# A change to a kernel

A Trainium2 kernel in Tile. Each change is traced through the code before it is run; then its result is given, and at the end why.

## The inputs

From the reference program:

~~~python
D_MODEL = 1024
BATCH = 1
SEQ = 512
DEPTH = 1
DEC_BATCH = 1
DEC_SEQ = 1024
PAST_LEN = 128
HEAD_DIM = 64
N_HEADS_DIL = 8
DIL_WIDTH = N_HEADS_DIL * HEAD_DIM
N_HEADS_GLA = 4
GLA_DK = 64
GLA_DV = 128
GLA_KEY_WIDTH = N_HEADS_GLA * GLA_DK
GLA_WIDTH = N_HEADS_GLA * GLA_DV
GLA_RANK = 16
GLA_TAU = 16.0
GLA_CHUNK = 64
DILATED_PATTERNS = ((128, 1), (512, 4), (2048, 16))
ROT_DIM = HEAD_DIM // 4
ROPE_THETA = 500000.0
D_FF = ((8 * D_MODEL // 3 + 255) // 256) * 256
EPS = 1e-6
NEG_INF = -1e30
PROJ_SPLITS = (DIL_WIDTH, DIL_WIDTH, DIL_WIDTH, GLA_KEY_WIDTH, GLA_KEY_WIDTH, GLA_WIDTH, GLA_WIDTH, 2 * GLA_RANK)
PROJ_WIDTH = sum(PROJ_SPLITS)
PROJ_OFFSETS = tuple(int(o) for o in np.cumsum(PROJ_SPLITS)[:-1])
kernel_name = "hybrid_gla_dilated_encoder"
_drawn_inputs = setup_inputs
def setup_inputs(seed: int = 0) -> dict:
    key = jax.random.key(seed)
    ks = jax.random.split(key, 16)
    f32 = jnp.float32
    nrm = lambda k, shape, scale: jax.random.normal(k, shape, f32) * scale
    gain = lambda k, n: jnp.ones((DEPTH, n), f32) + nrm(k, (DEPTH, n), 0.02)
    return {
        "x_prompt": nrm(ks[0], (BATCH, SEQ, D_MODEL), 1.0),
        "x_sample": nrm(ks[1], (DEC_BATCH, DEC_SEQ, D_MODEL), 1.0),
        "g_mix": gain(ks[2], D_MODEL),
        "w_in": nrm(ks[3], (DEPTH, D_MODEL, PROJ_WIDTH), D_MODEL ** -0.5),
        "w_gate_f": nrm(ks[4], (DEPTH, GLA_RANK, GLA_KEY_WIDTH), GLA_RANK ** -0.5),
        "b_gate_f": nrm(ks[5], (DEPTH, GLA_KEY_WIDTH), 0.1),
        "w_gate_b": nrm(ks[6], (DEPTH, GLA_RANK, GLA_KEY_WIDTH), GLA_RANK ** -0.5),
        "b_gate_b": nrm(ks[7], (DEPTH, GLA_KEY_WIDTH), 0.1),
        "g_gla": gain(ks[8], GLA_DV),
        "w_out": nrm(ks[9], (DEPTH, D_MODEL, D_MODEL), D_MODEL ** -0.5),
        "g_ffn": gain(ks[10], D_MODEL),
        "w_ffn_gate": nrm(ks[11], (DEPTH, D_MODEL, D_FF), D_MODEL ** -0.5),
        "w_ffn_up": nrm(ks[12], (DEPTH, D_MODEL, D_FF), D_MODEL ** -0.5),
        "w_ffn_down": nrm(ks[13], (DEPTH, D_FF, D_MODEL), D_FF ** -0.5),
        "g_final": jnp.ones((D_MODEL,), f32) + nrm(ks[14], (D_MODEL,), 0.02),
    }
def setup_inputs(seed=0):
    import zlib
    import numpy as np
    out = dict(_drawn_inputs(seed))
    spreads = {}
    factors = {'g_mix': 3.054,
     'b_gate_f': 3.951,
     'b_gate_b': 4.172,
     'g_gla': 6.339,
     'g_ffn': 4.206,
     'g_final': 2.873}
    for name, (base, spread) in spreads.items():
        noise = np.random.default_rng([zlib.crc32(name.encode()), seed]).standard_normal(out[name].shape)
        drawn = base * np.exp(spread * noise) if base else spread * noise
        out[name] = __import__('jax').numpy.asarray(drawn.astype(out[name].dtype))
    for name, factor in factors.items():
        out[name] = (out[name] * factor).astype(out[name].dtype)
    return out
~~~

## The kernel

This version passes the check below.

~~~python
from contextlib import ExitStack
from collections import deque
import numpy as np
import concourse.bass as bass
from concourse import mybir
from concourse.masks import make_identity
F32 = mybir.dt.float32
R32 = mybir.dt.float32r
I32 = mybir.dt.int32
AF = mybir.ActivationFunctionType
ALU = mybir.AluOpType
D = 1024
EPS = 1e-6
SEQS = [(0, 1024), (1024, 512)]
PSUM = bass.MemoryType.PSUM
def f32(ap):
    return ap.bitcast(F32)
def pa_phase(tc, x, w_in, g_mix, w_z, b_z, g_gla, c_bias, c_rope, c_tri, c_msk, catT, bcs, ident):
    nc = tc.nc
    st = ExitStack()
    E = st.enter_context
    sr = ExitStack()
    ER = sr.enter_context
    cst = E(tc.tile_pool(name="pa_c", bufs=1))
    hp = ER(tc.tile_pool(name="pa_h", bufs=8, side="right"))
    wp = ER(tc.tile_pool(name="pa_w", bufs=11, side="right"))
    rp = E(tc.tile_pool(name="pa_raw", bufs=3))
    dp = ER(tc.tile_pool(name="pa_d", bufs=1, side="right"))
    gp = E(tc.tile_pool(name="pa_g", bufs=1))
    tp = E(tc.tile_pool(name="pa_t", bufs=2))
    sp = E(tc.tile_pool(name="pa_s", bufs=3))
    pp = E(tc.tile_pool(name="pa_p", bufs=2))
    sm = E(tc.tile_pool(name="pa_sm", bufs=4))
    pj = E(tc.tile_pool(name="ps_pj", bufs=2, space=PSUM))
    psc = E(tc.tile_pool(name="ps_sc", bufs=2, space=PSUM))
    ptr = E(tc.tile_pool(name="ps_tr", bufs=2, space=PSUM))
    pv_ = E(tc.tile_pool(name="ps_pv", bufs=1, space=PSUM))
    pgl = E(tc.tile_pool(name="ps_gl", bufs=1, space=PSUM))
    V, A, G, PE = nc.vector, nc.scalar, nc.gpsimd, nc.tensor
    mh = cst.tile([128, 1], F32, name="mh")
    one = cst.tile([128, 1], F32, name="one")
    gm = cst.tile([128, 8], F32, name="gm")
    gg = cst.tile([128, 1], F32, name="gg")
    bias = cst.tile([128, 1920], F32, name="bias")
    rope = cst.tile([128, 8, 32], F32, name="rope")
    msk = cst.tile([128, 128], I32, name="msk")
    tri = cst.tile([128, 258], R32, name="tri")
    bz = cst.tile([128, 512], F32, name="bz")
    wz = cst.tile([128, 512], R32, name="wz")
    rstd = cst.tile([128, 12], F32, name="rstd")
    rstd8 = cst.tile([128, 12], F32, name="rstd8")
    V.memset(mh, -0.5)
    V.memset(one, 1.0)
    A.preload_act_table_set("natural_log_exp_and_others")
    def load_consts():
        nc.sync.dma_start(gg, g_gla)
        nc.sync.dma_start(rope, c_rope)
        nc.sync.dma_start(msk, c_msk)
        r = rp.tile([128, 512], F32, tag="raw", name="triraw")
        nc.sync.dma_start(r[:, :258], c_tri)
        A.copy(tri, r[:, :258])
        nc.sync.dma_start(bz, b_z.partition_broadcast(128))
        r = rp.tile([128, 512], F32, tag="raw", name="wzraw")
        V.memset(r, 0.0)
        for i in range(4):
            for d in range(2):
                dst = r[32 * i + 16 * d:32 * i + 16 * d + 16].rearrange("p (h d c) -> p h d c", d=2, c=64)
                nc.sync.dma_start(dst[:, :, d], w_z[d].rearrange("p (h c) -> p h c", c=64))
        A.copy(wz, r)
        V.tensor_tensor(wz[64:128], r[64:128], f32(wz)[64:128], op=ALU.subtract)
        nc.sync.dma_start(bias, c_bias)
    now = [0]
    tasks = {}
    def later(n, fn):
        tasks.setdefault(now[0] + n, []).append(fn)
    hh, hl, xin = {}, {}, {}
    def x_load(s, t):
        T = SEQS[s][0] // 128 + t
        xr = sp.tile([128, D], F32, tag="sc", name="xr")
        nc.sync.dma_start(xr, x[T * 128:(T + 1) * 128, :])
        xin[s, t] = xr
    def x_prep(s, t):
        T = SEQS[s][0] // 128 + t
        xr = xin.pop((s, t))
        h = hp.tile([128, 8, 128], R32, tag="hh", name="hh")
        l = hp.tile([128, 8, 128], R32, tag="hl", name="hl")
        hh[s, t], hl[s, t] = h, l
        for j in range(2):
            p = psc.tile([128, 4, 128], F32, tag="sc", name="pxt")
            for k in range(4):
                PE.transpose(p[:, k, :], xr[:, (4 * j + k) * 128:(4 * j + k + 1) * 128], ident)
            js = slice(4 * j, 4 * j + 4)
            A.copy(h[:, js], p)
            V.tensor_tensor(l[:, js], p, f32(h[:, js]), op=ALU.subtract)
        ss = sm.tile([128, 1], F32, tag="ss", name="ss")
        A.activation(xr, xr, AF.Square, accum_out=ss)
        ms = sm.tile([128, 1], F32, tag="ms", name="ms")
        G.tensor_scalar(ms, ss, 1.0 / D, EPS, op0=ALU.mult, op1=ALU.add)
        G.tensor_tensor(rstd[:, T:T + 1], ms, mh, op=ALU.pow)
        G.tensor_scalar(rstd8[:, T:T + 1], rstd[:, T:T + 1], 0.125, 1.0, op0=ALU.mult, op1=ALU.mult)
    W = {}
    def load_w(s, g, k, r=None):
        n = 416 if g == 0 else 384
        if r is None:
            r = rp.tile([128, 512], F32, tag="raw", name="wraw")
        nc.sync.dma_start(r[:, :n], w_in[g][:, k, :])
        h = wp.tile([128, 416], R32, tag="wh", name="wh")
        l = wp.tile([128, 416], R32, tag="wl", name="wl")
        A.activation(h[:, :n], r[:, :n], AF.Copy, scale=gm[:, k:k + 1])
        V.scalar_tensor_tensor(l[:, :n], r[:, :n], gm[:, k:k + 1], f32(h)[:, :n], op0=ALU.mult, op1=ALU.subtract)
        W[s, g, k] = (h, l)
    hs = {}
    def gates(s, t, ps):
        t0, S = SEQS[s]
        T = t0 // 128 + t
        g = tp.tile([128, 128], F32, tag="g32", bufs=1, name="g32")
        A.activation(g.rearrange("p (a b) -> p a b", a=4), ps[:, None, 384:416].to_broadcast([128, 4, 32]),
                     AF.Copy, scale=rstd[:, T:T + 1])
        bz_, bl_ = (pp, "pth"), (pp, "ptl")
        if s == 0 and t == 2:
            bz_, bl_ = (gp, "gqT"), (gp, "gat")
        if s == 0 and t == 3:
            bz_, bl_ = (gp, "gv"), (gp, "gr")
        def a():
            p = ptr.tile([128, 512], F32, tag="tr", name="ptr")
            PE.transpose(p[:, :128], g, ident)
            gs = tp.tile([128, 128], R32, tag="gs", bufs=1, name="gs")
            A.copy(gs, p[:, :128])
            for r in (32, 96):
                V.tensor_tensor(gs[r:r + 32], p[r:r + 32, :128], f32(gs)[r:r + 32], op=ALU.subtract)
            later(2, lambda: b(gs))
        def b(gs):
            zt = bz_[0].tile([128, 2, 512], F32, tag=bz_[1], name="zt")
            z, m = zt[:, 0], zt[:, 1]
            at = bl_[0].tile([128, 2, 512], R32, tag=bl_[1], name="lat")
            ah, al = at[:, 0], at[:, 1]
            p = ptr.tile([128, 512], F32, tag="tr", name="ptr")
            PE.matmul(p, lhsT=gs, rhs=wz, start=True, stop=True)
            V.tensor_tensor(z, p, bz, op=ALU.add)
            V.tensor_scalar(m, z, 0.0, None, op0=ALU.min)
            V.scalar_tensor_tensor(z, m, 2.0, z, op0=ALU.mult, op1=ALU.subtract)
            A.activation(z, z, AF.Exp)
            A.activation(z, z, AF.Ln, bias=one)
            G.tensor_tensor(z, m, z, op=ALU.subtract)
            A.copy(ah, z)
            G.tensor_tensor(al, z, f32(ah), op=ALU.subtract)
            later(9 if s == 0 and t < 4 else 6, lambda: c(m, ah, al))
        def c(m, ah, al):
            p = ptr.tile([128, 512], F32, tag="tr", name="ptr")
            for d in range(2):
                v4 = lambda q: q.rearrange("p (h d c) -> p h d c", d=2, c=64)[:, :, d]
                PE.matmul(v4(p), lhsT=tri[:, 128 * d:128 * d + 128], rhs=v4(ah), start=True, stop=False)
                PE.matmul(v4(p), lhsT=tri[:, 128 * d:128 * d + 128], rhs=v4(al), start=False, stop=True)
            A.copy(m, p)
            nc.sync.dma_start(bcs[t0 + t * 128:t0 + t * 128 + 128, :], m)
            p = ptr.tile([128, 512], F32, tag="tr", name="ptr")
            for i, q in enumerate((ah, al)):
                PE.matmul(p[0:2], lhsT=tri[:, 256:258], rhs=q, start=(i == 0), stop=(i == 1))
            hr = rp.tile([128, 512], F32, tag="raw", name="hr")[0:2]
            V.tensor_copy(hr, p[0:2])
            nc.sync.dma_start(hs[s][2 * t:2 * t + 2], hr)
            if t == S // 128 - 1:
                later(4, lambda: rhos(s))
        later(1, a)
    rho = {}
    def rhos(s):
        n = SEQS[s][1] // 128
        r = gp.tile([128, 4, 16], F32, tag="rho", name="rho")
        p = ptr.tile([128, 512], F32, tag="tr", name="ptr")
        for h in range(4):
            PE.transpose(p[:, 16 * h:16 * h + 2 * n], hs[s][0:2 * n, 128 * h:128 * h + 128], ident[0:2 * n, 0:2 * n])
        p3 = p[:, 0:64].rearrange("p (h c) -> p h c", h=4)
        V.tensor_copy(r[:, :, :2 * n], p3[:, :, :2 * n])
        r4 = r.rearrange("p h (t c) -> p h t c", c=2)
        V.tensor_tensor(r4[:, :, :n - 1, 0], r4[:, :, :n - 1, 1], r4[:, :, 1:n, 0], op=ALU.add)
        A.activation(r4[:, :, :n - 1, 0], r4[:, :, :n - 1, 0], AF.Exp)
        rho[s] = r4[:, :, :, 0]
    dil = {}
    def d_new(s, g):
        qk = dp.tile([128, 4, 1024], R32, tag="qk", name="qk")
        kl = dp.tile([128, 2, 1024], R32, tag="kl", name="kl")
        v = dp.tile([128, 8, 2, 128], R32, tag="v", name="v")
        dil[s, g] = (qk, kl, v)
    def d_evac(s, g, t, ps):
        T = SEQS[s][0] // 128 + t
        qk, kl, v = dil[s, g]
        a = tp.tile([128, 4, 2, 64], F32, tag="qk32", name="qk32")
        A.activation(a, ps[:, :256].rearrange("p (a d) -> p a d", d=64)[:, :, None, :].to_broadcast([128, 4, 2, 64]),
                     AF.Copy, scale=rstd[:, T:T + 1])
        a = a.rearrange("p a b d -> p (a b) d")
        pv3 = ps[:, 256:384].rearrange("p (h d) -> p h d", d=64)
        A.activation(v[:, t, :, 0:64], pv3, AF.Copy, scale=rstd[:, T:T + 1])
        V.scalar_tensor_tensor(v[:, t, :, 64:128], pv3, rstd[:, T:T + 1], f32(v[:, t, :, 0:64]),
                               op0=ALU.mult, op1=ALU.subtract)
        x16 = a[:, :, 0:16]
        w = tp.tile([128, 8, 16], F32, tag="rw", bufs=1, name="rw")
        cs = rope[:, t, :]
        R = G if s == 0 and g == 0 else V
        R.tensor_tensor(w[:, :, 0:8], a[:, :, 8:16], cs[:, None, 16:24].to_broadcast([128, 8, 8]), op=ALU.mult)
        R.tensor_tensor(w[:, :, 8:16], a[:, :, 0:8], cs[:, None, 24:32].to_broadcast([128, 8, 8]), op=ALU.mult)
        R.tensor_tensor(x16, x16, cs[:, None, 0:16].to_broadcast([128, 8, 16]), op=ALU.mult)
        R.tensor_tensor(x16, x16, w, op=ALU.add)
        def tr():
            p = ptr.tile([128, 4, 128], F32, tag="tr", name="ptr")
            for i in range(4):
                PE.transpose(p[:, i, :], a[:, 2 * i:2 * i + 2, :].rearrange("p a b -> p (a b)"), ident)
            sl = slice(t * 128, t * 128 + 128)
            A.copy(qk[:, :, sl], p)
            V.tensor_tensor(kl[:, :, sl], p[:, 2:4], f32(qk[:, 2:4, sl]), op=ALU.subtract)
            V.tensor_tensor(qk[64:128, 0:2, sl], p[64:128, 0:2], f32(qk[64:128, 0:2, sl]), op=ALU.subtract)
        later(4, tr)
    def attend(s, g):
        t0, S = SEQS[s]
        n = S // 128
        qk, kl, v = dil[s, g]
        units = [(h, t) for h in range(2) for t in range(n)]
        N = len(units)
        scs, pt = {}, {}
        def sc_(j):
            h, t = units[j]
            qs = qk[:, h, t * 128:t * 128 + 128]
            sc = sp.tile([128, 1024], F32, tag="sc", name="sc")
            mx = sm.tile([128, 2], F32, tag="mx", name="mx")
            for c in range(S // 512):
                p = psc.tile([128, 512], F32, tag="sc", name="psc")
                cs = slice(512 * c, 512 * c + 512)
                PE.matmul(p, lhsT=qs, rhs=qk[:, 2 + h, cs], start=True, stop=False)
                PE.matmul(p, lhsT=qs, rhs=kl[:, h, cs], start=False, stop=True)
                o = 896 - 128 * t + 512 * c
                V.tensor_tensor_reduce(sc[:, cs], p, bias[:, o:o + 512], scale=1.0, scalar=-3e38,
                                       op0=ALU.add, op1=ALU.max, accum_out=mx[:, c:c + 1])
            nm = sm.tile([128, 1], F32, tag="nm", name="nm")
            if S > 512:
                V.tensor_scalar(nm, mx[:, 0:1], mx[:, 1:2], -0.125, op0=ALU.max, op1=ALU.mult)
            else:
                V.tensor_scalar(nm, mx[:, 0:1], -0.125, None, op0=ALU.mult)
            l = sm.tile([128, 1], F32, tag="l", name="l")
            A.activation(sc[:, :S], sc[:, :S], AF.Exp, bias=nm, scale=0.125, accum_out=l)
            rl = sm.tile([128, 1], F32, tag="rl", name="rl")
            V.reciprocal(rl, l)
            G.tensor_scalar(sc[:, :S], sc[:, :S], rl, 1.0, op0=ALU.mult, op1=ALU.mult)
            scs[j] = sc
        def tr_(j):
            sc = scs.pop(j)
            i = j % 2
            if i == 0:
                for jj in range(n // 4):
                    pt[j // 2, jj] = (pp.tile([128, 4, 256], R32, tag="pth", name="pth"),
                                      pp.tile([128, 4, 256], R32, tag="ptl", name="ptl"))
            for jj in range(n // 4):
                p = ptr.tile([128, 4, 128], F32, tag="tr", name="ptr")
                for k in range(4):
                    PE.transpose(p[:, k, :], sc[:, (4 * jj + k) * 128:(4 * jj + k) * 128 + 128], ident)
                a, b = pt[j // 2, jj]
                a = a[:, :, i * 128:i * 128 + 128]
                A.copy(a, p)
                V.tensor_tensor(b[:, :, i * 128:i * 128 + 128], p, f32(a), op=ALU.subtract)
        def pv(m):
            h, t = units[2 * m]
            head = 2 * (g // 2) + h
            p = pv_.tile([128, 256], F32, tag="pv", name="pv")
            for k in range(n):
                a, b = pt[m, k // 4]
                PE.matmul(p, lhsT=v[:, k, h, :], rhs=a[:, k % 4, :], start=(k == 0), stop=False)
                PE.matmul(p, lhsT=v[:, k, h, :], rhs=b[:, k % 4, :], start=False, stop=(k == n - 1))
            o = tp.tile([64, 256], F32, tag="oT", name="oT")
            A.copy(o, p[64:128])
            V.tensor_tensor(o, p[0:64], o, op=ALU.add)
            nc.sync.dma_start(catT[64 * head:64 * head + 64, t0 + 128 * t:t0 + 128 * t + 256], o)
        for j in range(N + 3):
            if j < N:
                sc_(j)
            if j >= 4 and j % 2 == 0:
                pv((j - 4) // 2)
            if 2 <= j < N + 2:
                tr_(j - 2)
            yield
    gl = {}
    def g_new(s, g):
        d = {}
        for nm in ("qT", "at", "v", "r", "S"):
            d[nm] = gp.tile([128, 8, 128], F32, tag="g" + nm, name="g" + nm)
        gl[s, g] = d
    e_t = {}
    def g_gate(s, g, t):
        t0 = SEQS[s][0]
        hd = g // 2
        e = tp.tile([128, 2, 2, 64], F32, tag="e", name="e")
        nc.sync.dma_start(e[:, 1], bcs[t0 + t * 128:t0 + t * 128 + 128, hd * 128:hd * 128 + 128]
                          .rearrange("t (d c) -> t d c", d=2))
        A.activation(e[:, 0], e[:, 1], AF.Exp)
        A.activation(e[:, 1], e[:, 1], AF.Exp, scale=-1.0)
        e_t[s, g, t] = e
    def g_evac(s, g, t, ps):
        t0, S = SEQS[s]
        T = t0 // 128 + t
        n = S // 128
        hd = g // 2
        d = gl[s, g]
        e = e_t.pop((s, g, t))
        qi = tp.tile([128, 2, 64], F32, tag="qi", name="qi")
        ki = tp.tile([128, 2, 64], F32, tag="ki", name="ki")
        V.scalar_tensor_tensor(qi, ps[:, None, 0:64].to_broadcast([128, 2, 64]), rstd8[:, T:T + 1], e[:, 0],
                               op0=ALU.mult, op1=ALU.mult)
        V.scalar_tensor_tensor(ki, ps[:, None, 64:128].to_broadcast([128, 2, 64]), rstd[:, T:T + 1], e[:, 1],
                               op0=ALU.mult, op1=ALU.mult)
        A.activation(d["v"][:, t], ps[:, 128:256], AF.Copy, scale=rstd[:, T:T + 1])
        A.activation(d["r"][:, t], ps[:, 256:384], AF.Copy, scale=rstd[:, T:T + 1])
        kT = tp.tile([128, 128], F32, tag="kT", name="kT")
        qT = d["qT"][:, t]
        def tr():
            p = ptr.tile([128, 512], F32, tag="tr", name="ptr")
            PE.transpose(p[:, 0:128], qi.rearrange("p a b -> p (a b)"), ident)
            PE.transpose(p[:, 128:256], ki.rearrange("p a b -> p (a b)"), ident)
            A.copy(qT, p[:, 0:128])
            V.tensor_copy(kT, p[:, 128:256])
            later(2, att)
        def att():
            p = pgl.tile([128, 512], F32, tag="gl", name="pgl")
            pb = ptr.tile([128, 512], F32, tag="tr", name="ptr")
            PE.matmul(p[:, 128:256], lhsT=ki.rearrange("p a b -> p (a b)"), rhs=d["v"][:, t], start=True, stop=True)
            PE.matmul(p[:, 0:128], lhsT=kT[0:64], rhs=qT[0:64], start=True, stop=True)
            PE.matmul(pb[:, 0:128], lhsT=kT[64:128], rhs=qT[64:128], start=True, stop=True)
            at = d["at"][:, t]
            Sx = d["S"]
            u = gp.tile([128, 8, 128], F32, tag="gu", name="gu") if t == 0 else d["u"]
            d["u"] = u
            r = rho.get(s)
            A.copy(u[64:128, t], p[64:128, 128:256])
            if t == 0:
                A.copy(u[0:64, 0], p[0:64, 128:256])
            else:
                V.scalar_tensor_tensor(u[0:64, t], u[0:64, t - 1], r[0:64, hd, t - 1:t], p[0:64, 128:256],
                                       op0=ALU.mult, op1=ALU.add)
                G.tensor_scalar(Sx[0:64, t], u[0:64, t - 1], r[0:64, hd, t - 1:t], 1.0, op0=ALU.mult, op1=ALU.mult)
            A.copy(at, p[:, 0:128])
            V.copy_predicated(at, msk, pb[:, 0:128])
        later(4, tr)
    def g_scan(s, g):
        n = SEQS[s][1] // 128
        hd = g // 2
        d = gl[s, g]
        u, Sx = d["u"], d["S"]
        r = rho[s]
        for t in range(n - 2, -1, -1):
            G.tensor_scalar(Sx[64:128, t], u[64:128, t + 1], r[64:128, hd, t:t + 1], 1.0, op0=ALU.mult, op1=ALU.mult)
            if t > 0:
                G.tensor_tensor(u[64:128, t], u[64:128, t], Sx[64:128, t], op=ALU.add)
    def g_silu(s, g, c):
        rr = gl[s, g]["r"][:, 4 * c:4 * c + 4].rearrange("p a b -> p (a b)")
        zt = pp.tile([128, 2, 512], F32, tag="pth", name="zt")
        z, m = zt[:, 0], zt[:, 1]
        V.tensor_scalar(m, rr, 0.0, None, op0=ALU.min)
        V.scalar_tensor_tensor(z, m, 2.0, rr, op0=ALU.mult, op1=ALU.subtract)
        A.activation(z, z, AF.Exp)
        A.activation(z, z, AF.Ln, bias=one)
        V.tensor_tensor(z, m, z, op=ALU.subtract)
        A.activation(z, z, AF.Exp)
        G.tensor_tensor(rr, rr, z, op=ALU.mult)
    def g_out(s, g, t):
        t0, S = SEQS[s]
        n = S // 128
        hd = g // 2
        d = gl[s, g]
        p = psc.tile([128, 512], F32, tag="sc", name="pgo")
        PE.matmul(p[:, 0:128], lhsT=d["at"][:, t], rhs=d["v"][:, t], start=True, stop=False)
        r0 = 64 if t == 0 else 0
        r1 = 64 if t == n - 1 else 128
        PE.matmul(p[:, 0:128], lhsT=d["qT"][r0:r1, t], rhs=d["S"][r0:r1, t], start=False, stop=True)
        sq = tp.tile([128, 128], F32, tag="gsq", bufs=3, name="gsq")
        ss = sm.tile([128, 1], F32, tag="ss", name="ss")
        A.activation(sq, p[:, 0:128], AF.Square, accum_out=ss)
        ms = sm.tile([128, 1], F32, tag="ms", name="ms")
        rs = sm.tile([128, 1], F32, tag="rs", name="rs")
        G.tensor_scalar(ms, ss, 1.0 / 128, EPS, op0=ALU.mult, op1=ALU.add)
        G.tensor_tensor(rs, ms, mh, op=ALU.pow)
        V.scalar_tensor_tensor(sq, p[:, 0:128], rs, d["r"][:, t], op0=ALU.mult, op1=ALU.mult)
        def tr():
            p = ptr.tile([128, 512], F32, tag="tr", name="ptr")
            PE.transpose(p[:, 0:128], sq, ident)
            o = tp.tile([128, 128], F32, tag="goT", name="goT")
            A.activation(o, p[:, 0:128], AF.Copy, scale=gg)
            nc.sync.dma_start(catT[512 + 128 * hd:512 + 128 * hd + 128, t0 + 128 * t:t0 + 128 * t + 128], o)
        later(2, tr)
    att = [None, 0.0, 0.0]
    def att_steps():
        if att[0] is None:
            return
        att[2] += att[1]
        while att[2] >= 1.0 and att[0] is not None:
            att[2] -= 1.0
            if next(att[0], "end") == "end":
                att[0] = None
    def att_drain():
        while att[0] is not None:
            if next(att[0], "end") == "end":
                att[0] = None
    def tick():
        for fn in tasks.pop(now[0], ()):
            fn()
        att_steps()
        now[0] += 1
    steps = [(s, g) for s in range(2) for g in range(8)]
    x_load(0, 0)
    nc.sync.dma_start(gm, g_mix)
    x_prep(0, 0)
    big = [pp.tile([128, 2, 512], F32, tag="pth", name="wraw2") for _ in range(2)]
    raws = [None, None, big[0][:, 0], big[0][:, 1], big[1][:, 0], big[1][:, 1], None, None]
    for k in range(8):
        load_w(0, 0, k, raws[k])
    x_load(0, 1)
    x_load(0, 2)
    load_consts()
    for si, (s, g) in enumerate(steps):
        t0, S = SEQS[s]
        n = S // 128
        cols = 416 if g == 0 else 384
        nxt = steps[si + 1] if si + 1 < len(steps) else None
        if g == 0:
            hs[s] = gp.tile([16, 512], F32, tag="hs", name="hs")
        if g % 2 == 0:
            d_new(s, g)
        else:
            g_new(s, g)
            g_gate(s, g, 0)
            N = 2 * n + 3
            q = 4 * n
            def start(s=s, g=g, N=N, q=q):
                att[0], att[1], att[2] = attend(s, g - 1), N / (q - 7.0), 0.0
            later(6, start)
        if g % 2 == 0 and si > 0:
            ps_, pg = steps[si - 1]
            m = SEQS[ps_][1] // 128
            later(7, lambda ps_=ps_, pg=pg: g_scan(ps_, pg))
            for c in range(m // 4 - 1, -1, -1):
                later(4, lambda ps_=ps_, pg=pg, c=c: g_silu(ps_, pg, c))
            sp_ = 3 if n == 8 and m == 8 else 2 if m == 4 else 1
            for i in range(m):
                later((10 if m == 8 else 9) + sp_ * i, lambda ps_=ps_, pg=pg, t=m - 1 - i: g_out(ps_, pg, t))
        def mm(ps, t, k):
            wh, wl = W[s, g, k]
            a, b = hh[s, t], hl[s, t]
            for i, (l_, r_) in enumerate(((a, wh), (a, wl), (b, wh))):
                PE.matmul(ps[:, :cols], lhsT=l_[:, k, :], rhs=r_[:, :cols],
                          start=(k == 0 and i == 0), stop=(k == 7 and i == 2))
        for t in range(n):
            ps = pj.tile([128, 512], F32, tag="pj", name="pj")
            if s == 0 and g == 0:
                if t + 3 < n:
                    x_load(0, t + 3)
            for qd in range(4):
                for k in (2 * qd, 2 * qd + 1):
                    mm(ps, t, k)
                if s == 0 and g == 0 and qd == 3 and t + 1 < n:
                    x_prep(0, t + 1)
                if qd == 3:
                    if g % 2 == 0:
                        if t == 0:
                            att_drain()
                        if g == 0:
                            gates(s, t, ps)
                        d_evac(s, g, t, ps)
                    else:
                        g_evac(s, g, t, ps)
                        if t + 1 < n:
                            g_gate(s, g, t + 1)
                tick()
                if nxt:
                    j = 4 * (t - (n - 2)) + qd
                    if t == n - 2 and qd >= 1:
                        load_w(*nxt, qd - 1)
                    elif t == n - 1 and qd >= 1:
                        load_w(*nxt, qd + 2)
            if s == 0 and g == 7:
                if 3 <= t < 7:
                    x_load(1, t - 3)
                if t >= 4:
                    x_prep(1, t - 4)
        if nxt:
            for k in (6, 7):
                load_w(*nxt, k)
    att_drain()
    sr.close()
    yield pj
    s, g = steps[-1]
    while tasks:
        tick()
        yield
    g_scan(s, g)
    g_silu(s, g, 0)
    yield
    yield
    for t in range(3, -1, -1):
        g_out(s, g, t)
        tick()
        yield
        tick()
        yield
    while tasks:
        tick()
        yield
    st.close()
NF = 22
NT = 12
def of_phase(tc, x, catT, w_out, g_ffn, wg, wu, wd, g_fin, y, ident, before):
    nc = tc.nc
    V, A, G, PE = nc.vector, nc.scalar, nc.gpsimd, nc.tensor
    pj = next(before)
    sx = ExitStack()
    so = ExitStack()
    xr_p = sx.enter_context(tc.tile_pool(name="of_xr", bufs=1, side="right", reuse_waits="tile"))
    ct = so.enter_context(tc.tile_pool(name="of_ct", bufs=2, side="right", reuse_waits="tile"))
    wo = so.enter_context(tc.tile_pool(name="of_wo", bufs=1, side="right", reuse_waits="tile"))
    sw = ExitStack()
    wr = sw.enter_context(tc.tile_pool(name="of_wr", bufs=5, side="right", reuse_waits="tile"))
    x2 = [xr_p.tile([128, D], F32, name=f"x2_{i}") for i in range(2)]
    woh, cat = {}, {}
    def load_wo(k):
        raw = wr.tile([128, D], F32, tag="wraw", name="wraw")
        nc.sync.dma_start(raw, w_out[k])
        h = wo.tile([128, D], R32, name=f"woh{k}")
        l = wo.tile([128, D], R32, name=f"wol{k}")
        A.copy(h, raw)
        V.tensor_tensor(l, raw, f32(h), op=ALU.subtract)
        woh[k] = (h, l)
    def load_cat(t):
        raw = ct.tile([128, 8, 128], F32, tag="craw", bufs=1, name="craw")
        nc.sync.dma_start(raw, catT.rearrange("(k p) t -> p k t", p=128)[:, :, t * 128:(t + 1) * 128])
        h = ct.tile([128, 8, 128], R32, tag="ch", name="ch")
        l = ct.tile([128, 8, 128], R32, tag="cl", name="cl")
        A.copy(h, raw)
        V.tensor_tensor(l, raw, f32(h), op=ALU.subtract)
        cat[t] = (h, l)
    def o_mm(t, ps, k0, k1):
        h, l = cat[t]
        for k in range(k0, k1):
            wh, wl = woh[k]
            for i, (a, b) in enumerate(((h, wh), (h, wl), (l, wh))):
                for j in range(2):
                    PE.matmul(ps[j], lhsT=a[:, k, :], rhs=b[:, j * 512:(j + 1) * 512],
                              start=(k == 0 and i == 0), stop=(k == 7 and i == 2))
        if k1 == 8:
            for j in range(2):
                xs = x2[t][:, j * 512:(j + 1) * 512]
                V.tensor_tensor(xs, ps[j], xs, op=ALU.add)
    load_wo(0)
    load_cat(0)
    for k in range(1, 8):
        load_wo(k)
    sw.close()
    load_cat(1)
    for t in range(2):
        nc.sync.dma_start(x2[t], x[t * 128:(t + 1) * 128, :])
    work = [(t, k) for t in range(2) for k in range(8)]
    ps = None
    nb = 0
    for _ in before:
        nb += 1
        if nb > 3 and work:
            t, k = work.pop(0)
            if k == 0:
                ps = [pj.tile([128, 512], F32, tag="pj", name="pso") for _ in range(2)]
            o_mm(t, ps, k, k + 1)
    st = ExitStack()
    E = st.enter_context
    og = E(tc.tile_pool(name="of_g", bufs=2, reuse_waits="tile"))
    small = E(tc.tile_pool(name="of_small", bufs=4, reuse_waits="tile"))
    hpl = E(tc.tile_pool(name="of_h", bufs=1, reuse_waits="tile"))
    psA = E(tc.tile_pool(name="psA", bufs=4, space=PSUM, reuse_waits="tile"))
    psB = E(tc.tile_pool(name="psB", bufs=4, space=PSUM, reuse_waits="tile"))
    mh = small.tile([128, 1], F32, name="mh2", bufs=1)
    V.memset(mh, -0.5)
    x2 += [hpl.tile([128, D], F32, name=f"x2_{i}") for i in range(2, NT)]
    hh = [hpl.tile([128, 8, 512], R32, name=f"hh{i}") for i in range(2)]
    hl = [hpl.tile([128, 8, 512], R32, name=f"hl{i}") for i in range(2)]
    gB = og.tile([128, D], F32, tag="g", bufs=1, name="gB")
    for t in range(2, 4):
        nc.sync.dma_start(x2[t], x[t * 128:(t + 1) * 128, :])
    nc.sync.dma_start(gB, g_ffn.partition_broadcast(128))
    def rms(t, gain, out):
        ss = small.tile([128, 1], F32, tag="ss", name="ss")
        A.activation(out, x2[t], AF.Square, accum_out=ss)
        ms = small.tile([128, 1], F32, tag="ms", name="ms")
        G.tensor_scalar(ms, ss, 1.0 / D, EPS, op0=ALU.mult, op1=ALU.add)
        r = small.tile([128, 1], F32, tag="rs", name="rs")
        G.tensor_tensor(r, ms, mh, op=ALU.pow)
        V.scalar_tensor_tensor(out, x2[t], r, gain, op0=ALU.mult, op1=ALU.mult)
    h2 = {}
    def o_norm(t):
        h2[t] = og.tile([128, D], F32, tag="h2", bufs=3, name="h2")
        rms(t, gB, h2[t])
    def o_tr(t, j):
        s = h2[t]
        b, o = divmod(t, 4)
        ps = psB.tile([128, 4, 128], F32, tag="b", name="pst")
        for k in range(4):
            PE.transpose(ps[:, k, :], s[:, (4 * j + k) * 128:(4 * j + k + 1) * 128], ident)
        dh = hh[b][:, 4 * j:4 * j + 4, o * 128:(o + 1) * 128]
        dl = hl[b][:, 4 * j:4 * j + 4, o * 128:(o + 1) * 128]
        A.copy(dh, ps)
        V.tensor_tensor(dl, ps, f32(dh), op=ALU.subtract)
    for t, k in work:
        if k == 0:
            ps = [pj.tile([128, 512], F32, tag="pj", name="pso") for _ in range(2)]
        o_mm(t, ps, k, k + 1)
    for t in range(2):
        o_norm(t)
    for t in range(2, NT):
        if t == 2:
            load_cat(2)
        if t + 1 < NT:
            load_cat(t + 1)
        if t + 2 < NT:
            nc.sync.dma_start(x2[t + 2], x[(t + 2) * 128:(t + 3) * 128, :])
        ps = [psA.tile([128, 512], F32, tag="a", name="pso") for _ in range(2)]
        o_mm(t, ps, 0, 8)
        if t < 8:
            o_norm(t)
        if t - 2 < 8:
            o_tr(t - 2, 0)
            o_tr(t - 2, 1)
    so.close()
    sf = ExitStack()
    wp = sf.enter_context(tc.tile_pool(name="fw", bufs=3, side="right", reuse_waits="tile"))
    dp = sf.enter_context(tc.tile_pool(name="fd", bufs=3, side="right", reuse_waits="tile"))
    ap_ = sf.enter_context(tc.tile_pool(name="fa", bufs=2, side="right", reuse_waits="tile"))
    h3 = sf.enter_context(tc.tile_pool(name="of_h3", bufs=1, side="right", reuse_waits="tile"))
    hh.append(h3.tile([128, 8, 512], R32, name="hh2"))
    hl.append(h3.tile([128, 8, 512], R32, name="hl2"))
    W = {}
    def load_gu(f, which):
        raw = wp.tile([128, 8, 128], F32, tag="raw", name="raw")
        nc.sync.dma_start(raw, (wg if which == 0 else wu)[f])
        h = wp.tile([128, 8, 128], R32, tag="gh", name="gh")
        l = wp.tile([128, 8, 128], R32, tag="gl", name="gl")
        A.copy(h, raw)
        G.tensor_tensor(l, raw, f32(h), op=ALU.subtract)
        W[f, which] = (h, l)
    def load_d(f):
        raw = wp.tile([128, D], F32, tag="raw", name="raw")
        nc.sync.dma_start(raw, wd[f])
        r = []
        for j in range(2):
            h = dp.tile([128, 512], R32, tag="dh", name="dh")
            l = dp.tile([128, 512], R32, tag="dl", name="dl")
            rr = raw[:, j * 512:(j + 1) * 512]
            A.copy(h, rr)
            G.tensor_tensor(l, rr, f32(h), op=ALU.subtract)
            r.append((h, l))
        W[f, 2] = r
    act = {}
    def gu(f, tb, extra=()):
        pss = []
        ex = list(extra)
        for w in range(2):
            ps = psA.tile([128, 512], F32, tag="a", name="psg")
            wh, wl = W[f, w]
            for k in range(8):
                for i, (a, b) in enumerate(((wh, hh), (wh, hl), (wl, hh))):
                    PE.matmul(ps, lhsT=a[:, k, :], rhs=b[tb][:, k, :], start=(k == 0 and i == 0),
                              stop=(k == 7 and i == 2))
                if k in (3, 7) and ex:
                    ex.pop(0)()
            pss.append(ps)
        s = ap_.tile([128, 512], F32, tag="s", name="s")
        A.activation(s, pss[0], AF.Silu)
        V.tensor_tensor(s, pss[1], s, op=ALU.mult)
        h = ap_.tile([128, 512], R32, tag="ah", name="ah")
        l = ap_.tile([128, 512], R32, tag="al", name="al")
        A.copy(h, s)
        V.tensor_tensor(l, s, f32(h), op=ALU.subtract)
        act[f, tb] = (h, l)
    def dn(f, tb):
        h, l = act.pop((f, tb))
        for o in range(4):
            for j in range(2):
                dh, dl = W[f, 2][j]
                ps = psB.tile([128, 512], F32, tag="b", name="psd")
                sl = slice(o * 128, (o + 1) * 128)
                PE.matmul(ps, lhsT=h[:, sl], rhs=dh, start=True, stop=False)
                PE.matmul(ps, lhsT=h[:, sl], rhs=dl, start=False, stop=False)
                PE.matmul(ps, lhsT=l[:, sl], rhs=dh, start=False, stop=True)
                xs = x2[tb * 4 + o][:, j * 512:(j + 1) * 512]
                V.tensor_tensor(xs, ps, xs, op=ALU.add)
            if f == NF - 1:
                t = tb * 4 + o
                out = og.tile([128, D], F32, tag="h2", bufs=3, name="yo")
                rms(t, gF, out)
                nc.sync.dma_start(y[t * 128:(t + 1) * 128, :], out)
    load_gu(0, 0)
    load_gu(0, 1)
    prev = None
    for f in range(NF):
        for tb in range(3):
            if f == 0 and tb < 2:
                ts = range(8 + 2 * tb, 10 + 2 * tb)
                for t in ts:
                    o_norm(t)
                gu(f, tb, [lambda t=t, j=j: o_tr(t, j) for t in ts for j in range(2)])
            elif f == 0 and tb == 2:
                gu(f, tb)
                gF = og.tile([128, D], F32, tag="g", bufs=1, name="gF")
                nc.sync.dma_start(gF, g_fin.partition_broadcast(128))
            else:
                gu(f, tb)
            if tb == 0:
                load_d(f)
            if prev:
                dn(*prev)
            prev = (f, tb)
            if f + 1 < NF and tb >= 1:
                load_gu(f + 1, tb - 1)
    dn(*prev)
    sf.close()
    st.close()
    sx.close()
def consts():
    f=np.float32
    d=np.arange(1920)[None,:]-896-np.arange(128)[:,None]
    ad=abs(d)
    m=(ad<=64).astype(int)+((d%4==0)&(ad<=256))+((d%16==0)&(ad<=1024))
    bias=np.where(m>0,8*np.log(np.maximum(m,1)),-1e30).astype(f)
    inv=(np.float64(500000.0)**(-np.arange(0,16,2)/16.0)).astype(f)
    ang=np.arange(1024,dtype=f)[:,None]*inv[None,:]
    c=np.cos(ang.astype(np.float64)); s=np.sin(ang.astype(np.float64))
    rope=np.concatenate([c,c,-s,s],1).astype(f).reshape(8,128,32).transpose(1,0,2)
    i=np.arange(128)
    tf=((i[:,None]<=i[None,:]).astype(f)-(i[:,None]<=63).astype(f))/16
    tb=((i[:,None]>=i[None,:]).astype(f)-(i[:,None]>=64).astype(f))/16
    hi=np.stack([(i<64),(i>=64)],1).astype(f)/16
    tri=np.concatenate([tf,tb,hi],1).astype(f)
    msk=(i[:,None]>i[None,:]).astype(np.int32)
    return bias,np.ascontiguousarray(rope),tri,msk
def layout_win(w):
    w=w.reshape(8,128,3104).transpose(1,0,2)
    q,k,v=w[...,0:512],w[...,512:1024],w[...,1024:1536]
    qa,ka=w[...,1536:1792],w[...,1792:2048]
    va,ra,gl=w[...,2048:2560],w[...,2560:3072],w[...,3072:3104]
    out=[]
    for i in range(4):
        a=slice(128*i,128*i+128); b=slice(64*i,64*i+64)
        p=[q[...,a],k[...,a],v[...,a]]
        if i==0: p.append(gl)
        out.append(np.ascontiguousarray(np.concatenate(p,-1)))
        out.append(np.ascontiguousarray(np.concatenate([qa[...,b],ka[...,b],va[...,a],ra[...,a]],-1)))
    return out
def encoder_layer(tc, a, y):
    with tc.tile_pool(name="ident", bufs=1) as c:
        ident = c.tile([128, 128], F32, name="ident")
        make_identity(tc.nc, ident)
        catT = tc.dram_tile([1024, 1536], F32, name="catT")
        bcs = tc.dram_tile([1536, 512], F32, name="bcs")
        with tc.manual_schedule(engines={mybir.EngineType.PE}):
            pa = pa_phase(tc, a["x"], [a[f"w_in{i}"] for i in range(8)], a["g_mix"], a["w_z"], a["b_z"],
                          a["g_gla"], a["c_bias"], a["c_rope"], a["c_tri"], a["c_msk"], catT, bcs, ident)
            of_phase(tc, a["x"], catT, a["w_out"], a["g_ffn"], a["w_gate"], a["w_up"], a["w_down"],
                     a["g_final"], y, ident, pa)
def layout(i):
    x = np.concatenate([i["x_sample"][0], i["x_prompt"][0]], 0)
    bias, rope, tri, msk = consts()
    a = {
        "x": x,
        "g_mix": i["g_mix"][0].reshape(8, 128).T,
        "w_z": np.stack([i["w_gate_f"][0], i["w_gate_b"][0]]),
        "b_z": np.stack([i["b_gate_f"][0].reshape(4, 64), i["b_gate_b"][0].reshape(4, 64)], 1).reshape(512),
        "g_gla": i["g_gla"][0].reshape(128, 1),
        "w_out": i["w_out"][0].reshape(8, 128, 1024),
        "g_ffn": i["g_ffn"][0],
        "w_gate": i["w_ffn_gate"][0].reshape(8, 128, 22, 128).transpose(2, 1, 0, 3),
        "w_up": i["w_ffn_up"][0].reshape(8, 128, 22, 128).transpose(2, 1, 0, 3),
        "w_down": i["w_ffn_down"][0].reshape(22, 128, 1024),
        "g_final": i["g_final"],
        "c_bias": bias, "c_rope": rope, "c_tri": tri, "c_msk": msk,
    }
    for j, w in enumerate(layout_win(i["w_in"][0])):
        a[f"w_in{j}"] = w
    return {k: np.ascontiguousarray(v) for k, v in a.items()}
def kernel(**inputs):
    import concourse.bacc as _bacc
    import concourse.tile as _tile
    from concourse.bass_utils import run_bass_kernel_spmd as _run
    arrays = layout({k: np.asarray(v) for k, v in inputs.items()})
    nc = _bacc.Bacc("TRN2", target_bir_lowering=False, num_devices=1, dynamic_dma_scratch_size=1024)
    args = {
        k: nc.dram_tensor(f"in_{k}", v.shape, mybir.dt.from_np(v.dtype), kind="ExternalInput").ap()
        for k, v in arrays.items()
    }
    y = nc.dram_tensor("out_y", (1536, 1024), F32, kind="ExternalOutput").ap()
    with _tile.TileContext(nc) as tc:
        encoder_layer(tc, args, y)
    r = _run(nc, [{f"in_{k}": v for k, v in arrays.items()}], core_ids=[0])
    out = r.results[0]["out_y"]
    return out[1024:].reshape(1, 512, 1024), out[:1024].reshape(1, 1024, 1024)
~~~

## The check

Each version is built for the chip and then run in the instruction-level simulator with its race detector on. The run must end, and the outputs must be finite and agree with the reference within bounds. A version can fail by a data race, a semaphore race, a deadlock, NaN or inf, wrong values, a read of memory that it has not written, or a refusal by the build. The simulator fills memory that was never written with NaN and refuses most reads of bytes that still belong to an earlier tile. Tile gives a tile its slot at its first write; tiles of one tag take their slots in the order in which the code first writes them, while other ready work may be reordered; a deadlock over slots is found when the kernel is built.

## Change 1, to the kernel above

~~~diff
--- before.py
+++ after.py
@@ -144,7 +144,7 @@
             G.tensor_tensor(z, m, z, op=ALU.subtract)
             A.copy(ah, z)
             G.tensor_tensor(al, z, f32(ah), op=ALU.subtract)
-            later(9 if s == 0 and t < 4 else 6, lambda: c(m, ah, al))
+            later(9 if s == 0 and t < 4 else 7, lambda: c(m, ah, al))
         def c(m, ah, al):
             p = ptr.tile([128, 512], F32, tag="tr", name="ptr")
             for d in range(2):
@@ -161,7 +161,7 @@
             nc.sync.dma_start(hs[s][2 * t:2 * t + 2], hr)
             if t == S // 128 - 1:
                 later(4, lambda: rhos(s))
-        later(1, a)
+        later(2, a)
     rho = {}
     def rhos(s):
         n = SEQS[s][1] // 128
@@ -208,7 +208,7 @@
             A.copy(qk[:, :, sl], p)
             V.tensor_tensor(kl[:, :, sl], p[:, 2:4], f32(qk[:, 2:4, sl]), op=ALU.subtract)
             V.tensor_tensor(qk[64:128, 0:2, sl], p[64:128, 0:2], f32(qk[64:128, 0:2, sl]), op=ALU.subtract)
-        later(4, tr)
+        later(5 if s == 0 and g == 0 else 4, tr)
     def attend(s, g):
         t0, S = SEQS[s]
         n = S // 128
@@ -314,7 +314,7 @@
             PE.transpose(p[:, 128:256], ki.rearrange("p a b -> p (a b)"), ident)
             A.copy(qT, p[:, 0:128])
             V.tensor_copy(kT, p[:, 128:256])
-            later(2, att)
+            later(4 if g == 1 and t < 4 else 2, att)
         def att():
             p = pgl.tile([128, 512], F32, tag="gl", name="pgl")
             pb = ptr.tile([128, 512], F32, tag="tr", name="ptr")
@@ -427,7 +427,7 @@
             q = 4 * n
             def start(s=s, g=g, N=N, q=q):
                 att[0], att[1], att[2] = attend(s, g - 1), N / (q - 7.0), 0.0
-            later(6, start)
+            later(7 if s == 0 and g == 1 else 6, start)
         if g % 2 == 0 and si > 0:
             ps_, pg = steps[si - 1]
             m = SEQS[ps_][1] // 128
@@ -451,7 +451,7 @@
             for qd in range(4):
                 for k in (2 * qd, 2 * qd + 1):
                     mm(ps, t, k)
-                if s == 0 and g == 0 and qd == 3 and t + 1 < n:
+                if s == 0 and g == 0 and qd == (3 if t == 0 else 1) and t + 1 < n:
                     x_prep(0, t + 1)
                 if qd == 3:
                     if g % 2 == 0:
~~~

### Trace

1. Hunks.
- H1: `c` delay 6 to 7, except s=0, t<4. Touches `bcs`, `hs`, tags pth/ptl/raw, and the `rhos` tick.
- H2: `a` delay 1 to 2. Touches g32, gs, and all later gate ticks.
- H3: `d_evac.tr` delay 5 for s=0, g=0. Touches qk32 (bufs 2), qk, kl.
- H4: `att` delay 4 for g=1, t<4. Touches ki, kT (bufs 2), `rho.get(s)`, gu.
- H5: attention start 7 for s=0, g=1.
- H6: `x_prep(0, t+1)` at qd=1 for t>=1. Touches tags sc, hh/hl, rstd.

2. Ticks. Each tile takes four ticks. With step base B, qd=3 of tile t runs at now=B+4t+3, before that tick's tasks. After the change: `a` at B+4t+5, `b` at B+4t+7, `c` at B+4t+14 (delay 7) or B+4t+16 (delay 9). Before: B+4t+12 and B+4t+15.

3. Does `g_gate` read `bcs` before `c` writes it? For s=0, `g_gate(0,1,0)` is traced at now=32, and `c(0)` is at 16. `g_gate(t+1)` is traced at 32+4t+3. For t+1=7 that is 59, against `c(7)`=42. For s=1 the base is 256 and g=1 begins at relative 16. `g_gate(1,1,0)` is at 16 and `c(0)` at 14. `g_gate(1)` is at 19 and `c(1)` at 18. `g_gate(2)` is at 23 and `c(2)` at 22. `g_gate(3)` is at 27 and `c(3)` at 26. Every write is traced first, by one tick at the closest.

4. Is `rho` current at `r = rho.get(s)`? For s=0, `rhos` runs at 42+4=46. `att(t)` for g=1 runs at 32+4t+3+4+4 = 43+4t. t=0 at 43 does not use `r`. t=1 at 47 follows 46. For s=1, `c(3)`=26 and `rhos` runs at 30. `att(t)` = 16+4t+3+8 = 27+4t, so t=1 at 31 follows 30. `rhos` reads `hs` rows written by every `c`: s=0 `c(3)`=28, all before 46. Covered.

5. Order of the `u` chain. s=0 g=1: `att(3)`=55 and `att(4)`=32+16+3+6=57, so `u[0:64, t - 1]` is written first. s=1 g=1: `att(3)`=39. `g_scan` is at 32+7=39, the same tick. Order within the list decides.
- `later(7, ... g_scan)` is appended at the start of step g=2, at now=32.
- `g_evac(1,1,3)` runs at 31, and its `tr` at 35.
- `tr` appends `att` to tick 39 at now=35, after `g_scan`.
- `for fn in tasks.pop(now[0], ())` therefore traces `g_scan(1,1)` before `att(3)`.
- Before the change `att(3)` was at 37, ahead of 39.

6. Following step 5. With n=4, `g_scan` starts at t=2: `G.tensor_scalar(Sx[64:128, 2], u[64:128, 3], r[64:128, hd, 2:3], ...)`. `u[64:128, 3]` is written only by `A.copy(u[64:128, t], p[64:128, 128:256])` in `att(3)`, which is now traced later. `u` is this step's gu tile, allocated in `att(0)` at 27, and slices 0..2 are written at 27, 31 and 35. Dependencies follow trace order, so the GpSimd read comes first and the copy waits behind it. Tag gu has bufs=1, so the slice-3 bytes on partitions 64..127 hold data from the previous gu tile (s=0, g=7). This is a read of bytes that still belong to an earlier tile, on every schedule.

7. Slots earlier in the program.
- ki/kT (bufs 2) under H4: ki(t+2) is written at evac B+4t+11, before that tick's tasks, while `att(t)` at B+4t+11 reads ki(t). Does this deadlock? The V write of ki(t+2) waits for the release of ki(t), which needs the PE matmuls of `att(t)`. PE order is manual. The PE work traced between the two is the tasks of that tick. For s=0 these are `tr(t+1)` and `att(t)`. `att(t)` was appended at B+4t+7 during the tick, and `tr(t+1)` at B+4t+7 at evac, so `tr(t+1)` comes first. It needs ki(t+1), already written. `att(t)` needs kT(t), written at B+4t+7. No PE instruction ahead of it needs ki(t+2), and V may run other ready work. No cycle.
- qk32: `tr(t)` at 4t+8 is ahead of a(t+2) at 4t+11. Closed.
- g32 (bufs 1): read at 4t+5, rewritten at 4t+7. gs: read at 4t+7, rewritten at 4t+9. Both close.
- pth for s=0: zt(0) lives 7..16 and zt(1) 11..20. t=2 and t=3 use gp tags. zt(4) is written at 23 and zt(5) at 27, freed at 30 and 34. zt(6) is written at 31 and zt(7) at 35. Two slots suffice.
- gv/gr are freed at `c(3)`=28, before 35.
- pth for s=1: zt(0) 7..14, zt(1) 11..18, zt(2) at 15. Fits, alongside `g_silu` at 4.

8. H5. The last `tr` for s=0 g=0 is at 36 and attention starts at 39. pth is first needed at j=2, near tick 42 (rate 19/25). `c(6)`=38 and `c(7)`=42 are tasks, traced before `att_steps`. For s=1, attention starts at 22 with rate 11/9. `tr_(0)` falls near 24 and needs one pth slot, freed by `c(2)`=22. The next is needed at j=4, near 26, after `c(3)` in that tick. Closed.

9. H6. `x_prep(0,t+1)` pops `xin[0,t+1]`, loaded at or before the start of tile t-2. The sc tag has 3 slots. `x_load(t+3)` reuses the slot of x(t), prepared during tile t-1. hh has 8 slots for 8 tiles. `rstd[:, T+1]` is written earlier than before, still ahead of its readers.

10. Forecast. The slot checks show no build-time deadlock, though the ki reuse is tight. The certain fault is step 6: `g_scan(1,1)` reads `u[64:128, 3]` before `att(3)` writes it. The simulator is expected to refuse that read as stale data of an earlier gu tile.

Verdict before the run: it reads memory that it has not written, or goes out of bounds (chance of passing: 4 in 100).

### Result

The version read memory that it had not written, or went out of bounds.

~~~text
RuntimeError: Attempt to read data for sbuf tensor gu_8181 (id: 1328) accessed memory that's potentially conflicting with
  - gu_6290 (line 326, 
~~~

## Trying a fix

Steps 5 and 6 found this fault. `gu_8181` (id 1328) is likely the gu tile of s=1, g=1, and `gu_6290`, from line 326, the s=0, g=7 one; the message is cut there. The s=1, t=3 `att` must precede `g_scan`; only its delay needs undoing.

~~~diff
--- before.py
+++ after.py
@@ -315,5 +315,5 @@
             A.copy(qT, p[:, 0:128])
             V.tensor_copy(kT, p[:, 128:256])
-            later(4 if g == 1 and t < 4 else 2, att)
+            later(4 if g == 1 and t < 4 - s else 2, att)
         def att():
             p = pgl.tile([128, 512], F32, tag="gl", name="pgl")
~~~

For s=1, `att(3)` now runs at 37, before `g_scan` at 39 and after `att(2)` at 35. `att(1)` at 31 still follows `rhos` at 30. For s=0 nothing moves, and `att(7)` at 69 precedes its scan at 71. The failing version had already been built, so slots look safe, since ki and kT are only released earlier. A fault later in the run that the first one hid is the remaining risk, and it looks small. Chance of passing: 93 in 100.

The patched version passed the check.

The pass confirms that the reordered `att(3)` of s=1 was the fault and that no second one lay behind it in the check; the patched version was not run on a chip. The patch cures the fault, because the write of `u[64:128, 3]` is again traced before its read. It gives up the longer delay for that one tile. Moving `g_scan` from 7 to 8 would be another place. No hunk was tested alone.

## Why change 1 failed

`tick` traces its tasks in the order in which `later` appended them, and Tile takes dependencies from traced order. A reader traced before its writer therefore gets no wait on it. Before the change, delay 2 put the last `att` of s=1, g=1 at 37, two ticks ahead of `g_scan`.

By the code a chip would be harmed (not run): stale data would enter `Sx[64:128, 2]` and the backward chain, corrupting GLA head 0 for prompt tiles 0 to 2.

The trace in hindsight. Step 5 decided the case by the append order within tick 39, and step 6 followed it to the stale slice of the single-slot `gu` tile. The first result settles the doubt of step 7 about reusing `ki`: a slot deadlock is found at build time, and that version was built and reached simulation. The patched version passed with the other hunks in place, which agrees with steps 3, 4, 8 and 9 finding no fault in them.

To carry over. When a `later` delay is raised under a condition such as `t < 4`, recount its tick for each sequence length, the last tile of the shortest above all. Compare it with every reader of what the task writes, whether deferred or traced directly like `g_gate`, and on an equal tick check which is traced first; between two tasks that is the one appended first.
